# A change to a kernel

A Trainium2 kernel in raw Bass. Each change is traced through the code before it is run; then its result is given, and at the end why.

## The inputs

From the reference program:

~~~python
D_MODEL = 1024
BATCH = 1
SEQ = 256
DEPTH = 2
N_MIXERS = 2
N_ATTN_LAYERS = (DEPTH + 1) // 2
N_GDN_LAYERS = DEPTH // 2
D_FF = 2816
NORM_EPS = 1e-6
ATTN_Q_HEADS = 16
ATTN_KV_HEADS = 4
ATTN_HEAD_DIM = 64
ATTN_GROUP = ATTN_Q_HEADS // ATTN_KV_HEADS
WINDOW = 128
ATTN_BLOCK = 128
ROPE_DIM = ATTN_HEAD_DIM // 4
ROPE_THETA = 500000.0
ATTN_Q_W = ATTN_Q_HEADS * ATTN_HEAD_DIM
ATTN_KV_W = ATTN_KV_HEADS * ATTN_HEAD_DIM
ATTN_IN = ATTN_Q_W + 2 * ATTN_KV_W
GDN_HEADS = 8
GDN_DK = 128
GDN_DV = 128
GDN_CONV = 4
GDN_CHUNK = 64
GDN_QK_W = GDN_HEADS * GDN_DK
GDN_V_W = GDN_HEADS * GDN_DV
GDN_CONV_W = 2 * GDN_QK_W + GDN_V_W
GDN_IN = GDN_CONV_W + GDN_V_W + 2 * GDN_HEADS
kernel_name = "hybrid_swa_sink_gdn_macaron"
_drawn_inputs = setup_inputs
def setup_inputs(seed: int = 0) -> dict:
    key = jax.random.key(seed)
    ks = jax.random.split(key, 24)
    f32 = jnp.float32
    def nrm(k, shape, fan_in):
        return jax.random.normal(k, shape, f32) * (fan_in ** -0.5)
    def gain(k, shape):
        return 1.0 + 0.05 * jax.random.normal(k, shape, f32)
    x = jax.random.normal(ks[0], (BATCH, SEQ, D_MODEL), f32)
    positions = (jnp.arange(SEQ, dtype=jnp.int32)[None, :]
                 + jax.random.randint(ks[1], (BATCH, 1), 0, 4096, dtype=jnp.int32))
    dt = jnp.exp(jax.random.uniform(ks[17], (N_GDN_LAYERS, GDN_HEADS), f32, np.log(1e-3), np.log(1e-1)))
    return {
        "x": x,
        "positions": positions,
        "ffn1_norm": gain(ks[2], (DEPTH, D_MODEL)),
        "ffn1_w_gate_up": nrm(ks[3], (DEPTH, D_MODEL, 2 * D_FF), D_MODEL),
        "ffn1_w_down": nrm(ks[4], (DEPTH, D_FF, D_MODEL), D_FF),
        "mix_norm": gain(ks[5], (DEPTH, D_MODEL)),
        "ffn2_norm": gain(ks[6], (DEPTH, D_MODEL)),
        "ffn2_w_gate_up": nrm(ks[7], (DEPTH, D_MODEL, 2 * D_FF), D_MODEL),
        "ffn2_w_down": nrm(ks[8], (DEPTH, D_FF, D_MODEL), D_FF),
        "attn_w_in": nrm(ks[9], (N_ATTN_LAYERS, D_MODEL, ATTN_IN), D_MODEL),
        "attn_b_in": 0.02 * jax.random.normal(ks[10], (N_ATTN_LAYERS, ATTN_IN), f32),
        "attn_sinks": jax.random.normal(ks[11], (N_ATTN_LAYERS, ATTN_Q_HEADS), f32),
        "attn_w_out": nrm(ks[12], (N_ATTN_LAYERS, ATTN_Q_W, D_MODEL), ATTN_Q_W),
        "attn_b_out": 0.02 * jax.random.normal(ks[13], (N_ATTN_LAYERS, D_MODEL), f32),
        "gdn_w_in": nrm(ks[14], (N_GDN_LAYERS, D_MODEL, GDN_IN), D_MODEL),
        "gdn_conv_w": nrm(ks[15], (N_GDN_LAYERS, GDN_CONV, GDN_CONV_W), GDN_CONV),
        "gdn_A_log": jnp.log(jax.random.uniform(ks[16], (N_GDN_LAYERS, GDN_HEADS), f32, 1.0, 16.0)),
        "gdn_dt_bias": dt + jnp.log(-jnp.expm1(-dt)),
        "gdn_norm_w": gain(ks[18], (N_GDN_LAYERS, GDN_DV)),
        "gdn_w_out": nrm(ks[19], (N_GDN_LAYERS, GDN_V_W, D_MODEL), GDN_V_W),
        "final_norm": gain(ks[20], (D_MODEL,)),
    }
def setup_inputs(seed=0):
    import zlib
    import numpy as np
    out = dict(_drawn_inputs(seed))
    spreads = {}
    factors = {'gdn_norm_w': 2.681}
    for name, (base, spread) in spreads.items():
        noise = np.random.default_rng([zlib.crc32(name.encode()), seed]).standard_normal(out[name].shape)
        drawn = base * np.exp(spread * noise) if base else spread * noise
        out[name] = __import__('jax').numpy.asarray(drawn.astype(out[name].dtype))
    for name, factor in factors.items():
        out[name] = (out[name] * factor).astype(out[name].dtype)
    return out
~~~

## The kernel

This version passes the check below. Parts that the changes do not touch are left out, as marked.

~~~python
from contextlib import ExitStack
import numpy as np
import concourse.bass as bass
from concourse import mybir
ALU = mybir.AluOpType
ACT = mybir.ActivationFunctionType
F32 = mybir.dt.float32
F32R = mybir.dt.float32r
BF16 = mybir.dt.bfloat16
I32 = mybir.dt.int32
AX = mybir.AxisListType.X
P = 128
D = 1024
SEQ = 256
TT = SEQ // P
KT = D // P
DFF = 2816
FC = 256
NCH = DFF // FC
EPS = 1e-6
BANK = 512
UNIT = 2048
RING = 4
HQ, HKV, DH = 16, 4, 64
PAIRS = HQ // 2
ROT = 8
THETA = 500000.0
MASKED = -1e30
GH, DK = 8, 128
HG = 4
NG = GH // HG
CONV = 4
LEVELS = [2, 4, 8, 16, 32, 64]
GU_UNITS = 2 * NCH
DOWN_UNITS = DFF // (2 * P)
FFN_UNITS = GU_UNITS + DOWN_UNITS
ATT_IN_UNITS, OUT_UNITS = 6, D // (2 * P)
GDN_IN_UNITS = 4 * NG * 2
U_FFN = [0] * 4
U_FFN[0] = 0
U_ATT = U_FFN[0] + FFN_UNITS
U_ATT_OUT = U_ATT + ATT_IN_UNITS
U_FFN[1] = U_ATT_OUT + OUT_UNITS
U_FFN[2] = U_FFN[1] + FFN_UNITS
U_GDN = U_FFN[2] + FFN_UNITS
U_GDN_OUT = U_GDN + GDN_IN_UNITS
U_FFN[3] = U_GDN_OUT + OUT_UNITS
U_END = U_FFN[3] + FFN_UNITS
E_FFN, E_ATT, E_GDN = [0, 2, 3, 5], 1, 4
GDN_COLS = [part * D + g * HG * DK for g in range(NG) for part in range(4)]
ATT_COLS = [D, 0, BANK]
A_LOADS = G_LOADS = 4
GATE_G = 7
NORM_ROWS, CONV_ROWS = 2 * 3 * KT, CONV * 3 * D // P
def norm_col(e, kt):
    return (e % 3) * 2 * KT + (e // 3) * KT + kt
def quarters(e):
    if e in (0, E_GDN, 6):
        return [(t, half) for t in range(TT) for half in range(2)]
    return [(t, half) for half in range(2) for t in range(TT)]
RSTD_FFN, RSTD_ATT, RSTD_GDN, RSTD_FINAL = [1, 3, 4, 7], 2, 4, 7
RESIDUAL_UNIT = [U_ATT, U_FFN[1], U_FFN[2], U_GDN, U_FFN[3], U_END]
PHASE_UNIT = [U_FFN[0], U_ATT, U_FFN[1], U_FFN[2], U_GDN, U_FFN[3]]
POOL_UNITS = [U_GDN + 5 + 2 * n for n in range(4 * NG)]
def splits(u):
    by_pool = sum(v <= u for v in POOL_UNITS)
    return by_pool if u in POOL_UNITS else u + 1 - by_pool
ATT_BANKS = [(6, 7), (0, 1), (2, 3)]
HALF_PAIRS = PAIRS // 2
ITEMS = [(t, p) for c in range(2) for t in range(TT) for p in range(c * HALF_PAIRS, (c + 1) * HALF_PAIRS)]
FILLS = [f for i in range(0, len(ITEMS), 2)
         for f in ([(i, i + 1)] if ITEMS[i][0] == 0 else [(i,), (i + 1,)])]
ITEM_FILL = [n for n, items in enumerate(FILLS) for _ in items]
STEPS = len(ITEMS) + 3
PROBS = 4
Q_BIAS_STEP, Q_STEP = 5, 7
Q_FIRST, Q_PARTS = 10, [2, 1, 1, 1, 1]
OUT_FIRST, OUT_PARTS = 12, [1] * 6 + [2]
FIRST_FILLS = 6
Q_FILL = FIRST_FILLS + sum(items[-1] + 2 <= Q_STEP for items in FILLS)
FILL_NO = [FIRST_FILLS + n + (2 if items[-1] + 2 > Q_STEP else 0) for n, items in enumerate(FILLS)]
OUTS = [(c, t) for c in range(2) for t in range(TT)]
OUT_LAST = [max(i for i, (t1, p) in enumerate(ITEMS) if t1 == t and p // HALF_PAIRS == c) for c, t in OUTS]
OUT_PV = [ITEM_FILL[i] + 1 for i in OUT_LAST]
OUT_STEP = [i + 4 for i in OUT_LAST]
CONV_BANKS = [(0, 1), (2, 3), (6, 7)]
R_BANK, KK_BANK, QK_BANK = [2, 3], [6, 2], [7, 3]
Y_BANK, Z_BANK, ZT_BANK = [2, 3], [6, 0], [7, 1]
U_BANK, O_BANK, W_BANK, S_BANK, QS_BANK = [2, 6], [7, 3], 3, 6, 2
RHO, RK = 12, 13
FILL_Q, FILL_K, FILL_A, FILL_X, FILL_AQK, FILL_V, FILL_O, FILLS_G = range(0, 16, 2)
EVACS_G = 10
TWO_PI = 2 * np.pi
TURN = [6.28125, 0.001935302734375, TWO_PI - 6.28125 - 0.001935302734375]
ROUND = 12582912.0
PI_BELOW = 3.1415925
INV_FREQ = THETA ** (-np.arange(0, 2 * ROT, 2, dtype=np.float32) / (2 * ROT))
def build(nc, x, positions, ffn1_norm, ffn1_w_gate_up, ffn1_w_down, mix_norm, ffn2_norm,
# ... lines 99 to 101 left out
    with ctx:
        def sb(name, shape, dt=F32, where=ctx):
            return where.enter_context(nc.sbuf_tensor(name, shape, dt))
        def sem(name):
            return ctx.enter_context(nc.semaphore(name))
        sb("to_grid_0", [P, 96])
        x_sb = sb("x_sb", [P, TT, D])
        xT_hi = sb("xT_hi", [P, KT, SEQ], F32R)
        xT_lo = sb("xT_lo", [P, KT, SEQ], F32R)
        w_raw = [sb(f"w_raw{i}", [P, UNIT]) for i in range(RING)]
        w_hi = [sb(f"w_hi{i}", [P, UNIT], F32R) for i in range(RING)]
        w_lo = [sb(f"w_lo{i}", [P, UNIT], F32R) for i in range(RING)]
        y_sb = sb("y_sb", [P, TT, D])
        ident = sb("ident", [P, P])
        diag_rstd = sb("diag_rstd", [P, TT, P])
        norm_cols = sb("norm_cols", [P, NORM_ROWS])
# ... lines 118 to 160 left out
        with ExitStack() as gdn_mem:
# ... lines 162 to 183 left out
            with ExitStack() as late:
                gU = sb("gU", [P, TT, HG, P], F32, late)
                Lm = [sb(f"Lm{t}", [P, HG, P], F32, late) for t in range(TT)]
                AT = [sb(f"AT{t}", [P, HG, P], F32, late) for t in range(TT)]
                Y = [sb(f"Y{t}", [P, HG, P], F32, late) for t in range(TT)]
                X = [sb(f"X{t}", [P, HG, P], F32, late) for t in range(TT)]
                XT = [sb(f"XT{t}", [P, HG, P], F32, late) for t in range(TT)]
        bank = [ctx.enter_context(nc.psum_tensor(f"bank{i}", [P, BANK], F32)) for i in range(8)]
        ENTER_BANKS = [4, 2]
        ACC = [(6, 7), (0, 1)]
        GATE_UP = [(6, 7), (0, 1), (2, 3)]
        def gu_banks(j):
            return GATE_UP[0] if j == 0 else GATE_UP[1] if j % 2 else GATE_UP[2]
        raw_loaded = [sem(f"raw_loaded{i}") for i in range(RING)]
        first_hi = sem("first_hi")
        first_split = sem("first_split")
        hi_ready = sem("hi_ready")
        split_ready = sem("split_ready")
        pool_split = sem("pool_split")
        unit_done = sem("unit_done")
        x_loaded = [sem(f"x_loaded{t}") for t in range(TT)]
        rows_loaded = sem("rows_loaded")
        conv_loaded = sem("conv_loaded")
        ident_ready = sem("ident_ready")
        cols_psum = sem("cols_psum")
        cols_ready = sem("cols_ready")
# ... lines 210 to 212 left out
        xT_psum = sem("xT_psum")
        xT_hi_ready = sem("xT_hi_ready")
        xT_lo_ready = sem("xT_lo_ready")
# ... lines 216 to 302 left out
        def rounds(eng, f, body):
            if f == 0:
                body(0)
            with eng.Fori(1 if f == 0 else 0, (NCH - 1) // 2) as i:
                body(i)
        def wait_split(eng, u0, i=0):
            if u0 in POOL_UNITS:
                eng.wait_ge(pool_split, splits(u0))
            else:
                eng.wait_ge(split_ready, splits(u0) + 4 * i)
        def block_columns(ap, b, odd):
            return ap.rearrange("p (n h b) -> p n h b", h=2, b=b)[:, :, odd, :]
        def looped(i):
            return not isinstance(i, int)
        block = ctx.enter_context(nc.Block())
        def raw_wait(u0, i):
            return 32 * (u0 // RING + 1) + 32 * i
        @block.sync
        def _(sp):
            def load(u0, i, src):
                if u0 >= RING or looped(i):
                    wait_split(sp, u0 - RING, i)
                for half in range(2):
                    dst, s = src(half)
                    sp.dma_start(dst(w_raw[u0 % RING]), s).then_inc(raw_loaded[u0 % RING], 16)
            def gate_up(u0, i, w, kh, c):
                v = w.rearrange("(h t p) (g c n) -> h g c p t n", h=2, t=4, p=P, g=2, c=NCH)
                load(u0, i, lambda g: (
                    lambda raw: raw[:].rearrange("p (t g n) -> p t g n", t=4, g=2)[:, :, g, :], v[kh, g, c]))
                if u0 == 0:
                    load_x(1)
            def rows(u0, w, d):
                v = w.rearrange("(d t p) n -> d t p n", t=2, p=P)
                load(u0, 0, lambda t: (lambda raw: raw[:, t * D:(t + 1) * D], v[d, t]))
            def columns(u0, w, kh, col):
                v = w.rearrange("(h s t p) n -> h s p t n", h=2, s=2, t=2, p=P)
                load(u0, 0, lambda s: (
                    lambda raw: raw[:, s * D:(s + 1) * D].rearrange("p (t n) -> p t n", t=2),
                    v[kh, s][:, :, col:col + BANK]))
            def ffn(f, w_gu, w_down):
                u = U_FFN[f]
                for kh in range(2):
                    gate_up(u + kh, 0, w_gu, kh, 0)
                def two_chunks(i):
                    for c in range(2):
                        for kh in range(2):
                            gate_up(u + 2 + 2 * c + kh, i, w_gu, kh, 2 * i + 1 + c)
                rounds(sp, f, two_chunks)
                for d in range(DOWN_UNITS):
                    rows(u + GU_UNITS + d, w_down, d)
            def load_x(t):
                sp.dma_start(x_sb[:, t, :], x[0, t * P:(t + 1) * P, :]).then_inc(x_loaded[t], 16)
            load_x(0)
            for n, w in enumerate([ffn1_norm, mix_norm, ffn2_norm]):
                sp.dma_start(norm_rows[n * 2 * KT:(n + 1) * 2 * KT, :],
                             w.rearrange("l (t p) -> (l t) p", p=P)).then_inc(rows_loaded, 16)
            ffn(0, ffn1_w_gate_up[0], ffn1_w_down[0])
            for n, col in enumerate(ATT_COLS):
                for kh in range(2):
                    columns(U_ATT + 2 * n + kh, attn_w_in[0], kh, col)
            for d in range(OUT_UNITS):
                rows(U_ATT_OUT + d, attn_w_out[0], d)
            ffn(1, ffn2_w_gate_up[0], ffn2_w_down[0])
            ffn(2, ffn1_w_gate_up[1], ffn1_w_down[1])
            for n, col in enumerate(GDN_COLS):
                for kh in range(2):
                    columns(U_GDN + 2 * n + kh, gdn_w_in[0], kh, col)
            for d in range(OUT_UNITS):
                rows(U_GDN_OUT + d, gdn_w_out[0], d)
            ffn(3, ffn2_w_gate_up[1], ffn2_w_down[1])
            for t in range(TT):
                for half in range(2):
                    at = slice(half * BANK, (half + 1) * BANK)
                    sp.wait_ge(y_ready, 2 * t + half + 1)
                    sp.dma_start(out[0, t * P:(t + 1) * P, at], y_sb[:, t, at]).then_inc(out_stored, 16)
            sp.wait_ge(out_stored, 16 * 2 * TT)
        @block.gpsimd
        def _(pool):
            steps = [0]
            def after(ins):
                steps[0] += 1
                ins.then_inc(pool_step, 1)
                pool.wait_ge(pool_step, steps[0])
# ... lines 386 to 400 left out
            def rotate(v, t, heads):
                r1, r2 = v[:, :, 0:ROT], v[:, :, ROT:2 * ROT]
                sin, cos = sincos[:, 0, t, 0:heads, :], sincos[:, 1, t, 0:heads, :]
                m = [r[:, 0:heads, :] for r in rot]
                pool.tensor_tensor(m[0], r1, cos, ALU.mult)
                pool.tensor_tensor(m[1], r2, sin, ALU.mult)
                pool.tensor_tensor(m[2], r2, cos, ALU.mult)
                after(pool.tensor_tensor(m[3], r1, sin, ALU.mult))
                pool.tensor_tensor(r1, m[0], m[1], ALU.subtract)
                return pool.tensor_tensor(r2, m[2], m[3], ALU.add)
# ... lines 411 to 454 left out
            def split_lo(u):
                pool.wait_ge(hi_ready, u + 1)
                pool.tensor_tensor(w_lo[u % RING][:], w_raw[u % RING][:], w_hi[u % RING][:].bitcast(F32),
                                   ALU.subtract).then_inc(pool_split, 1)
            def decay_rows(g):
                for t in range(TT):
                    for h in range(HG):
                        z = pool.tensor_scalar(gU[:, t, h, :], upper[:], gates[:, 1, t, HG * g + h:HG * g + h + 1],
                                               None, ALU.mult)
                    z.then_inc(gU_ready, 1)
# ... lines 465 to 486 left out
        def _(act):
            def split_hi(u0, i=0):
                act.wait_ge(raw_loaded[u0 % RING], raw_wait(u0, i))
                if u0 >= RING:
                    act.wait_ge(unit_done, u0 - RING + 1 + 4 * i)
                act.activation(w_hi[u0 % RING][:], w_raw[u0 % RING][:], ACT.Copy).then_inc(hi_ready, 1)
            def square(e, t, src, junk):
                act.activation(junk, src, ACT.Square, accum_out=ssq[:, t:t + 1]).then_inc(ssq_ready, 1)
            def root(n, cols=slice(0, TT)):
                act.wait_ge(inv_ready, n)
                act.activation(rstd[:, cols], inv_ms[:, cols], ACT.Sqrt).then_inc(rstd_ready, 1)
            def enter_hi(e, ns=range(4)):
                for n in ns:
                    t, half = quarters(e)[n]
                    act.wait_ge(xT_psum, 4 * e + n + 1)
                    for j in range(4):
                        kt = 4 * half + j
                        z = act.activation(xT_hi[:, kt, t * P:(t + 1) * P],
                                           bank[ENTER_BANKS[t] + half][:, j * P:(j + 1) * P], ACT.Copy,
                                           scale=norm_cols[:, norm_col(e, kt):norm_col(e, kt) + 1])
                    z.then_inc(xT_hi_ready, 1)
            def hT_hi_part(f, j, i):
                act.wait_ge(hT_psum, NCH * f + j + 1 + 2 * i)
                act.activation(hT_hi[:, bass.ds((j + 2 * i) * BANK, BANK)], bank[4 + j % 2][:],
                               ACT.Copy).then_inc(hT_hi_ready, 1)
            def gate_chunk(f, j, i, before):
                u, c = U_FFN[f] + 2 * j, NCH * f + j
                act.wait_ge(unit_done, u + 2 + 4 * i)
                for t in range(TT):
                    if c >= 2 or looped(i):
                        act.wait_ge(h_ready, 2 * (c - 2) + t + 1 + 4 * i)
                    act.activation(silu_g[j % 2][:, t, :], bank[gu_banks(j)[t]][:, 0:FC], ACT.Silu,
                                   scale=rstd[:, t:t + 1]).then_inc(silu_ready, 1)
                split_hi(u + 4, i)
                if before:
                    hT_hi_part(f, j - 1, i)
                split_hi(u + 5, i)
            def ffn(f):
                e, u = E_FFN[f], U_FFN[f]
                if f == 0:
                    enter_hi(e, range(1, 2))
                    split_hi(1)
                    enter_hi(e, range(2, 4))
                    split_hi(2)
                else:
                    enter_hi(e)
                for t in range(TT):
                    square(e, t, x_sb[:, t, :], y_sb[:, t, :])
                split_hi(u + RING - 1)
                if f == 3:
                    act.wait_ge(unit_done, U_FFN[3])
                    act.dma_start(final_w[:], final_norm.rearrange("(o n) -> o n", o=1).broadcast_to([P, D])
                                  ).then_inc(final_loaded, 16)
                root(RSTD_FFN[f])
                act.wait_ge(rstd_ready, RSTD_FFN[f])
                gate_chunk(f, 0, 0, False)
                if f == 0:
                    act.wait_ge(cols_psum, 2)
                    act.activation(conv_cols[:], bank[5][:, 0:CONV_ROWS], ACT.Copy).then_inc(conv_cols_ready, 1)
                def two_chunks(i):
                    gate_chunk(f, 1, i, True)
                    gate_chunk(f, 2, i, True)
                rounds(act, f, two_chunks)
                for d in range(DOWN_UNITS - 1):
                    if u + GU_UNITS + d + RING < U_END:
                        split_hi(u + GU_UNITS + d + RING)
                    if d == 0:
                        hT_hi_part(f, NCH - 1, 0)
            act.dma_start(conv_rows,
                          gdn_conv_w[0].rearrange("j (t p) -> (j t) p", p=P)).then_inc(conv_loaded, 16)
            act.wait_ge(cols_psum, 1)
            act.activation(norm_cols[:], bank[0][:, 0:NORM_ROWS], ACT.Copy).then_inc(cols_ready, 1)
            act.wait_ge(cols_ready, 1)
            act.wait_ge(raw_loaded[0], raw_wait(0, 0))
            for j in range(4):
                at = slice(j * BANK, (j + 1) * BANK)
                act.activation(w_hi[0][:, at], w_raw[0][:, at], ACT.Copy).then_inc(first_hi if j < 3 else hi_ready, 1)
                if j == 0:
                    enter_hi(0, range(1))
            ffn(0)
            enter_hi(E_ATT)
            act.wait_ge(unit_done, U_ATT)
            act.dma_start(b_in[:], attn_b_in[0:1, :].broadcast_to([P, 3 * BANK])).then_inc(a_loaded, 16)
            act.dma_start(b_out[:], attn_b_out[0:1, :].broadcast_to([P, D])).then_inc(a_loaded, 16)
            act.dma_start(sink[:], attn_sinks[0:1, :].broadcast_to([P, HQ])).then_inc(a_loaded, 16)
# ... lines 572 to 578 left out
            act.activation(sincos[:].rearrange("p s t h r -> p (s t h r)"),
                           ang[:].rearrange("p s t a -> p (s t a)"), ACT.Sin).then_inc(rope_ready, 1)
            def att_evac(f, dst, src):
                act.wait_ge(a_fill, f + 1)
                act.activation(dst, src, ACT.Copy).then_inc(a_evac, 1)
            split_hi(U_ATT + 4)
            split_hi(U_ATT + 5)
# ... lines 586 to 590 left out
            def q_evac(c, f0):
                for t in range(TT):
                    att_evac(f0 + t, qT[:, 4 * c:4 * c + 4, t * P:(t + 1) * P],
                             bank[4 + (f0 + t) % 2][:].rearrange("p (k n) -> p k n", k=4))
# ... lines 595 to 660 left out
            def squares(g, f, row, signal):
                t = f % 2
                act.wait_ge(g_fill, FILLS_G * g + f + 1)
                for h in range(HG):
                    z = act.activation(Lm[t][:, h, :], bank[4 + f % 2][:, h * DK:(h + 1) * DK], ACT.Square,
                                       accum_out=sc[:, row, t, h:h + 1])
                z.then_inc(signal, 1)
            def g_copy(g, f, dst):
                act.wait_ge(g_fill, FILLS_G * g + f + 1)
                act.activation(dst, bank[4 + f % 2][:].rearrange("p (h n) -> p h n", h=HG),
                               ACT.Copy).then_inc(g_evac_act, 1)
            def copy(ready, value, dst, b, signal):
                act.wait_ge(ready, value)
                act.activation(dst, bank[b][:].rearrange("p (h n) -> p h n", h=HG), ACT.Copy).then_inc(signal, 1)
            for g in range(NG):
                def b_and_a():
                    act.wait_ge(ba_psum, 1)
                    act.activation(ba_T[:], bank[6][:, 0:SEQ], ACT.Copy).then_inc(ba_ready, 1)
                def k_squares():
                    for t in range(TT):
                        squares(g, FILL_K + t, 1, kq_ssq)
# ... lines 682 to 736 left out
                for t in range(TT):
                    act.wait_ge(g_fill, FILLS_G * g + FILL_O + t + 1)
                    act.activation(g_oT_hi[:, HG * g:HG * (g + 1), t * P:(t + 1) * P],
                                   bank[4 + t][:].rearrange("p (h n) -> p h n", h=HG),
                                   ACT.Copy).then_inc(o_hi_ready, 1)
            for d in range(OUT_UNITS - 1):
                split_hi(U_GDN_OUT + d + RING)
# ... lines 744 to 750 left out
        def _(dve):
            steps = [0]
            def after(ins):
                steps[0] += 1
                ins.then_inc(vec_step, 1)
                dve.wait_ge(vec_step, steps[0])
            def split_lo(u0, i=0):
                dve.wait_ge(hi_ready, u0 + 1 + 4 * i)
                dve.tensor_tensor(w_lo[u0 % RING][:], w_raw[u0 % RING][:], w_hi[u0 % RING][:].bitcast(F32),
                                  ALU.subtract).then_inc(split_ready, 1)
            def residual(e, n, factor):
                t, half = quarters(e)[n]
                if n < 3:
                    dve.wait_ge(acc_done, 3 * (e - 1) + n + 1)
                else:
                    dve.wait_ge(unit_done, RESIDUAL_UNIT[e - 1])
                dve.scalar_tensor_tensor(x_sb[:, t, half * BANK:(half + 1) * BANK], bank[ACC[t][half]][:],
                                         factor, x_sb[:, t, half * BANK:(half + 1) * BANK],
                                         ALU.mult, ALU.add).then_inc(resid_ready, 1)
            def enter_lo(e, n):
                t, half = quarters(e)[n]
                dve.wait_ge(xT_hi_ready, 4 * e + n + 1)
                for j in range(4):
                    kt = 4 * half + j
                    z = dve.scalar_tensor_tensor(
                        xT_lo[:, kt, t * P:(t + 1) * P], bank[ENTER_BANKS[t] + half][:, j * P:(j + 1) * P],
                        norm_cols[:, norm_col(e, kt):norm_col(e, kt) + 1],
                        xT_hi[:, kt, t * P:(t + 1) * P].bitcast(F32), ALU.mult, ALU.subtract)
                z.then_inc(xT_lo_ready, 1)
            def inverse_rms(count, cols=slice(0, TT)):
                dve.wait_ge(ssq_ready, count)
                after(dve.tensor_scalar(mean_sq[:, cols], ssq[:, cols], 1.0 / D, EPS, ALU.mult, ALU.add))
                dve.reciprocal(inv_ms[:, cols], mean_sq[:, cols]).then_inc(inv_ready, 1)
            def hT_lo_part(f, j, i):
                dve.wait_ge(hT_hi_ready, NCH * f + j + 1 + 2 * i)
                at = bass.ds((j + 2 * i) * BANK, BANK)
                dve.tensor_tensor(hT_lo[:, at], bank[4 + j % 2][:], hT_hi[:, at].bitcast(F32),
                                  ALU.subtract).then_inc(hT_lo_ready, 1)
            def gate_chunk(f, j, i, before):
                u, c = U_FFN[f] + 2 * j, NCH * f + j
# ... lines 791 to 801 left out
            def enter(e, factor, scaled=False):
                if scaled:
                    for t in range(TT):
                        for half in range(2):
                            residual(e, 2 * t + half, factor)
                        inverse_rms(TT * e + t + 1, slice(t, t + 1))
                        dve.wait_ge(rstd_ready, RSTD_GDN + t + 1)
                        dve.tensor_scalar(diag_rstd[:, t, :], ident[:], rstd[:, t:t + 1], None,
                                          ALU.mult).then_inc(diag_ready, 1)
                    for n in range(4):
                        enter_lo(e, n)
                    split_lo(PHASE_UNIT[e] + 2)
                else:
                    if e:
                        for n in range(3):
                            residual(e, n, factor)
                        enter_lo(e, 0)
                    enter_lo(e, 1)
                    if e:
                        residual(e, 3, factor)
                    else:
                        split_lo(1)
                    enter_lo(e, 2)
                    enter_lo(e, 3)
                    split_lo(PHASE_UNIT[e] + 2)
                    inverse_rms(TT * (e + 1))
            def ffn(f, factor):
                u = U_FFN[f]
                enter(E_FFN[f], factor)
                split_lo(u + RING - 1)
                dve.wait_ge(rstd_ready, RSTD_FFN[f])
                gate_chunk(f, 0, 0, False)
                def two_chunks(i):
                    gate_chunk(f, 1, i, True)
                    gate_chunk(f, 2, i, True)
                rounds(dve, f, two_chunks)
                for d in range(DOWN_UNITS - 2):
                    if u + GU_UNITS + d + RING < U_END:
                        split_lo(u + GU_UNITS + d + RING)
                    if d == 0:
                        hT_lo_part(f, NCH - 1, 0)
            dve.wait_ge(cols_ready, 1)
            for j in range(4):
                at = slice(j * BANK, (j + 1) * BANK)
                if j < 3:
                    dve.wait_ge(first_hi, j + 1)
                else:
                    dve.wait_ge(hi_ready, 1)
                dve.tensor_tensor(w_lo[0][:, at], w_raw[0][:, at], w_hi[0][:, at].bitcast(F32),
                                  ALU.subtract).then_inc(first_split if j < 3 else split_ready, 1)
                if j == 0:
                    enter_lo(0, 0)
            ffn(0, None)
            enter(E_ATT, 0.5)
            split_lo(U_ATT + RING - 1)
# ... lines 857 to 872 left out
            after(dve.tensor_scalar(ang[:, 1], ang[:, 1], TWO_PI / 4, None, ALU.add))
            dve.tensor_scalar(ang[:], ang[:], PI_BELOW, -PI_BELOW, ALU.min, ALU.max).then_inc(angle_ready, 1)
            dve.wait_ge(unit_done, U_ATT + 2)
            dve.wait_ge(a_zero, 1)
# ... lines 877 to 886 left out
            def q_bias(c):
                dve.wait_ge(unit_done, U_ATT + 4 + 2 * c)
                for t in range(TT):
                    dve.scalar_tensor_tensor(y_sb[:, t, c * BANK:(c + 1) * BANK], bank[ATT_BANKS[1 + c][t]][:], rstd[:, t:t + 1],
                                             b_in[:, c * BANK:(c + 1) * BANK], ALU.mult,
                                             ALU.add).then_inc(q_biased, 1)
# ... lines 893 to 958 left out
            def gate(ins):
                gsteps[0] += 1
                ins.then_inc(gate_dve, 1)
                return gsteps[0]
            def flat(heads):
                return heads[:].rearrange("p h n -> p (h n)")
            def narrow(b, size):
                return bank[b][:, 0:HG * P // 2].rearrange("p (m b) -> p m b", b=size)
            gsteps = [0]
            for g in range(NG):
# ... lines 969 to 1079 left out
                for t in range(TT):
                    dve.wait_ge(o_hi_ready, 4 + TT * g + t + 1)
                    dst = slice(t * P, (t + 1) * P)
                    dve.tensor_tensor(g_oT_lo[:, HG * g:HG * (g + 1), dst],
                                      bank[4 + t][:].rearrange("p (h n) -> p h n", h=HG),
                                      g_oT_hi[:, HG * g:HG * (g + 1), dst].bitcast(F32),
                                      ALU.subtract).then_inc(o_lo_ready, 1)
            for d in range(OUT_UNITS - 2):
                split_lo(U_GDN_OUT + d + RING)
# ... lines 1089 to 1100 left out
        def _(pe):
            def products(out_ap, a, b, start, stop, **kw):
                pe.matmul(out_ap, a[0], b[0], start=start, stop=False, **kw)
                pe.matmul(out_ap, a[0], b[1], start=False, stop=False, **kw)
                return pe.matmul(out_ap, a[1], b[0], start=False, stop=stop, **kw)
            def xT(kt, t):
                at = slice(t * P, (t + 1) * P)
                return xT_hi[:, kt, at], xT_lo[:, kt, at]
            def ring(u0, at):
                return w_hi[u0 % RING][:, at], w_lo[u0 % RING][:, at]
            def enter(e, n):
                t, half = quarters(e)[n]
                if e == 0:
                    pe.wait_ge(x_loaded[t], 16)
                elif e == E_GDN:
                    pe.wait_ge(diag_ready, t + 1)
                else:
                    pe.wait_ge(resid_ready, 4 * (e - 1) + n + 1)
                for j in range(4):
                    kt = 4 * half + j
                    dst = bank[ENTER_BANKS[t] + half][:, j * P:(j + 1) * P]
                    src = x_sb[:, t, kt * P:(kt + 1) * P]
                    if e == E_GDN:
                        z = pe.matmul(dst, src, diag_rstd[:, t, :], start=True, stop=True)
                    else:
                        z = pe.transpose(dst, src, ident[:])
                z.then_inc(xT_psum, 1)
            def in_unit(u0, i, kh, banks, e=None):
                if u0 or looped(i):
                    wait_split(pe, u0, i)
                for t in range(TT):
                    if e is not None:
                        pe.wait_ge(xT_lo_ready, 4 * e + quarters(e).index((t, kh)) + 1)
                    for j in range(4):
                        if u0 == 0 and not looped(i) and t == 0:
                            if j < 3:
                                pe.wait_ge(first_split, j + 1)
                            else:
                                wait_split(pe, u0)
                        z = products(bank[banks[t]][:], xT(4 * kh + j, t), ring(u0, slice(j * BANK, (j + 1) * BANK)),
                                     start=(kh == 0 and j == 0), stop=(kh == 1 and j == 3))
                        if e == 0 and kh == 0 and t == 0 and j >= 2:
                            enter(e, j)
                    if t == TT - 1:
                        z.then_inc(unit_done, 1)
                    if e and kh == 0:
                        enter(e, 2 + t)
            def gate_chunk(f, j, i):
                u, c = U_FFN[f] + 2 * j, NCH * f + j
                if j and (c >= 2 or looped(i)):
                    pe.wait_ge(h_ready, 2 * (c - 1) + 4 * i)
                for kh in range(2):
                    in_unit(u + kh, i, kh, gu_banks(j), E_FFN[f] if j == 0 else None)
            def h_transposes(f, j, i):
                c = NCH * f + j
                pe.wait_ge(h_ready, 2 * c + 2 + 4 * i)
                for k in range(2):
                    for t in range(TT):
                        z = pe.transpose(bank[4 + j % 2][:, k * SEQ + t * P:k * SEQ + (t + 1) * P],
                                         h_row[j % 2][:, t, k * P:(k + 1) * P], ident[:])
                z.then_inc(hT_psum, 1)
# ... lines 1162 to 1183 left out
            def hT(kt, t):
                at = slice(kt * SEQ + t * P, kt * SEQ + (t + 1) * P)
                return hT_hi[:, at], hT_lo[:, at]
            def ffn(f, e_next):
                gate_chunk(f, 0, 0)
                if f == 0:
                    pe.wait_ge(conv_loaded, 16)
                    pe.transpose(bank[5][:, 0:CONV_ROWS], conv_rows,
                                 ident[0:CONV_ROWS, 0:CONV_ROWS]).then_inc(cols_psum, 1)
                def two_chunks(i):
                    gate_chunk(f, 1, i)
                    h_transposes(f, 0, i)
                    gate_chunk(f, 2, i)
                    h_transposes(f, 1, i)
                rounds(pe, f, two_chunks)
                for d in range(DOWN_UNITS):
                    out_unit(U_FFN[f] + GU_UNITS, d, DOWN_UNITS, hT,
                             lambda kt, t: pe.wait_ge(hT_lo_ready, NCH * f + kt // 2 + 1), e_next)
                    if d == 1:
                        h_transposes(f, NCH - 1, 0)
            pe.wait_ge(ident_ready, 1)
            pe.wait_ge(rows_loaded, 16 * 3)
            pe.transpose(bank[0][:, 0:NORM_ROWS], norm_rows, ident[0:NORM_ROWS, 0:NORM_ROWS]).then_inc(cols_psum, 1)
            for n in range(2):
                enter(0, n)
            ffn(0, E_ATT)
            def a_bank(f):
                if f >= 2:
                    pe.wait_ge(a_evac, f - 1)
                return bank[4 + f % 2]
            def a_fill4(f, sources):
                b = a_bank(f)
                for n, s in enumerate(sources):
                    z = pe.transpose(b[:, n * P:(n + 1) * P], s, ident[:])
                z.then_inc(a_fill, 1)
            def q_part(ms):
                for m in ms:
                    kh, t, j = m // 8, m // 4 % 2, m % 4
                    if m % 8 == 0:
                        wait_split(pe, U_ATT + 4 + kh)
                    z = products(bank[ATT_BANKS[2][t]][:], xT(4 * kh + j, t),
                                 ring(U_ATT + 4 + kh, slice(j * BANK, (j + 1) * BANK)),
                                 start=(kh == 0 and j == 0), stop=(kh == 1 and j == 3))
                    if m % 8 == 7:
                        z.then_inc(unit_done, 1)
            def att_o(kt, t):
                at = slice(t * P, (t + 1) * P)
                return a_oT_hi[:, kt, at], a_oT_lo[:, kt, at]
            def out_part(ms):
                for m in ms:
                    d, half, j = m // 4, m // 2 % 2, m % 2
                    if m == 0:
                        pe.wait_ge(o_lo_ready, 2)
                    if m % 4 == 0:
                        wait_split(pe, U_ATT_OUT + d)
                    products(bank[ACC[1][half]][:], att_o(2 * d + j, 1),
                             ring(U_ATT_OUT + d, slice(j * D + half * BANK, j * D + (half + 1) * BANK)),
                             start=(m % 2 == 0 and d == 0), stop=False)
            def q_fills(c, f):
                for t in range(TT):
                    pe.wait_ge(q_rot, 2 * c + t + 1)
                    a_fill4(f + t, [y_sb[:, t, c * BANK + m * P:c * BANK + (m + 1) * P] for m in range(4)])
# ... lines 1246 to 1337 left out
            def heads(b, a, m, ready=None):
                for h in range(HG):
                    z = pe.matmul(bank[b][:, h * P:(h + 1) * P], a(h), m(h), start=True, stop=True)
                return z
            def half_heads(to, a, m, b, odd):
                for h in range(HG):
                    z = pe.matmul(bank[to][:, h * P // 2:(h + 1) * P // 2].rearrange("p (n b) -> p n b", b=b),
                                  a[:, h, :], block_columns(m[:, h, :], b, odd), start=True, stop=True)
                return z
            def o_transposes(g):
                for t in range(TT):
                    pe.wait_ge(O_final, TT * g + t + 1)
                    g_transposes(g, FILL_O + t, lambda t, h: Lm[t][:, h, :])
# ... lines 1351 to 1454 left out
            def gdn_o(kt, t):
                at = slice(t * P, (t + 1) * P)
                return g_oT_hi[:, kt, at], g_oT_lo[:, kt, at]
# ... lines 1458 to 1464 left out
_INS = ["x", "positions", "ffn1_norm", "ffn1_w_gate_up", "ffn1_w_down", "mix_norm", "ffn2_norm",
# ... lines 1466 to 1468 left out
_OUT = (1, SEQ, D)
def kernel(**inputs):
# ... lines 1471 to 1474 left out
    for name in _INS:
        a = np.ascontiguousarray(inputs[name])
        arrays[f"in_{name}"] = a
        args.append(nc.dram_tensor(f"in_{name}", a.shape, mybir.dt.from_np(a.dtype), kind="ExternalInput").ap())
    args.append(nc.dram_tensor("out_0", _OUT, F32, kind="ExternalOutput").ap())
# ... lines 1480 to 1483 left out
~~~

## The check

Each version is built for the chip and then run in the instruction-level simulator with its race detector on. The run must end, and the outputs must be finite and agree with the reference within bounds. A version can fail by a data race, a semaphore race, a deadlock, NaN or inf, wrong values, a read of memory that it has not written, or a refusal by the build. The simulator fills memory that was never written with NaN and refuses most reads of bytes that still belong to an earlier tile.

## Change 1, to the kernel above

~~~diff
--- before.py
+++ after.py
@@ -21,6 +21,7 @@
 BANK = 512
 UNIT = 2048
 RING = 4
+FIRST = 3
 HQ, HKV, DH = 16, 4, 64
 PAIRS = HQ // 2
 ROT = 8
@@ -55,7 +56,7 @@
 def norm_col(e, kt):
     return (e % 3) * 2 * KT + (e // 3) * KT + kt
 def quarters(e):
-    if e in (0, E_GDN, 6):
+    if e in (E_GDN, 6):
         return [(t, half) for t in range(TT) for half in range(2)]
     return [(t, half) for half in range(2) for t in range(TT)]
 RSTD_FFN, RSTD_ATT, RSTD_GDN, RSTD_FINAL = [1, 3, 4, 7], 2, 4, 7
@@ -190,18 +191,22 @@
                 XT = [sb(f"XT{t}", [P, HG, P], F32, late) for t in range(TT)]
         bank = [ctx.enter_context(nc.psum_tensor(f"bank{i}", [P, BANK], F32)) for i in range(8)]
         ENTER_BANKS = [4, 2]
+        FIRST_BANKS = [4, 0, 1, 3]
         ACC = [(6, 7), (0, 1)]
         GATE_UP = [(6, 7), (0, 1), (2, 3)]
         def gu_banks(j):
             return GATE_UP[0] if j == 0 else GATE_UP[1] if j % 2 else GATE_UP[2]
         raw_loaded = [sem(f"raw_loaded{i}") for i in range(RING)]
+        part_loaded = [[sem(f"part_loaded{u}_{j}") for j in range(4)] for u in range(FIRST)]
         first_hi = sem("first_hi")
         first_split = sem("first_split")
+        part_hi = sem("part_hi")
+        part_split = sem("part_split")
         hi_ready = sem("hi_ready")
         split_ready = sem("split_ready")
         pool_split = sem("pool_split")
         unit_done = sem("unit_done")
-        x_loaded = [sem(f"x_loaded{t}") for t in range(TT)]
+        x_loaded = [[sem(f"x_loaded{t}_{half}") for half in range(2)] for t in range(TT)]
         rows_loaded = sem("rows_loaded")
         conv_loaded = sem("conv_loaded")
         ident_ready = sem("ident_ready")
@@ -316,7 +321,7 @@
             return not isinstance(i, int)
         block = ctx.enter_context(nc.Block())
         def raw_wait(u0, i):
-            return 32 * (u0 // RING + 1) + 32 * i
+            return 32 * (u0 // RING + (0 if u0 % RING < FIRST else 1)) + 32 * i
         @block.sync
         def _(sp):
             def load(u0, i, src):
@@ -329,8 +334,10 @@
                 v = w.rearrange("(h t p) (g c n) -> h g c p t n", h=2, t=4, p=P, g=2, c=NCH)
                 load(u0, i, lambda g: (
                     lambda raw: raw[:].rearrange("p (t g n) -> p t g n", t=4, g=2)[:, :, g, :], v[kh, g, c]))
-                if u0 == 0:
-                    load_x(1)
+            def first_part(u0, j):
+                v = ffn1_w_gate_up[0].rearrange("(h t p) (g c n) -> h t c p g n", h=2, t=4, p=P, g=2, c=NCH)
+                sp.dma_start(w_raw[u0][:, j * BANK:(j + 1) * BANK].rearrange("p (g n) -> p g n", g=2),
+                             v[u0 % 2, j, u0 // 2]).then_inc(part_loaded[u0][j], 16)
             def rows(u0, w, d):
                 v = w.rearrange("(d t p) n -> d t p n", t=2, p=P)
                 load(u0, 0, lambda t: (lambda raw: raw[:, t * D:(t + 1) * D], v[d, t]))
@@ -341,21 +348,34 @@
                     v[kh, s][:, :, col:col + BANK]))
             def ffn(f, w_gu, w_down):
                 u = U_FFN[f]
-                for kh in range(2):
-                    gate_up(u + kh, 0, w_gu, kh, 0)
+                if f:
+                    for kh in range(2):
+                        gate_up(u + kh, 0, w_gu, kh, 0)
                 def two_chunks(i):
                     for c in range(2):
                         for kh in range(2):
-                            gate_up(u + 2 + 2 * c + kh, i, w_gu, kh, 2 * i + 1 + c)
+                            if u + 2 + 2 * c + kh >= FIRST or looped(i):
+                                gate_up(u + 2 + 2 * c + kh, i, w_gu, kh, 2 * i + 1 + c)
                 rounds(sp, f, two_chunks)
                 for d in range(DOWN_UNITS):
                     rows(u + GU_UNITS + d, w_down, d)
-            def load_x(t):
-                sp.dma_start(x_sb[:, t, :], x[0, t * P:(t + 1) * P, :]).then_inc(x_loaded[t], 16)
-            load_x(0)
-            for n, w in enumerate([ffn1_norm, mix_norm, ffn2_norm]):
-                sp.dma_start(norm_rows[n * 2 * KT:(n + 1) * 2 * KT, :],
-                             w.rearrange("l (t p) -> (l t) p", p=P)).then_inc(rows_loaded, 16)
+            def load_x(t, half):
+                at = slice(half * BANK, (half + 1) * BANK)
+                sp.dma_start(x_sb[:, t, at], x[0, t * P:(t + 1) * P, at]).then_inc(x_loaded[t][half], 16)
+            load_x(0, 0)
+            first_part(0, 0)
+            first_part(0, 1)
+            load_x(1, 0)
+            first_part(0, 2)
+            first_part(0, 3)
+            load_x(0, 1)
+            first_part(1, 0)
+            first_part(1, 1)
+            load_x(1, 1)
+            first_part(1, 2)
+            first_part(1, 3)
+            for j in range(4):
+                first_part(2, j)
             ffn(0, ffn1_w_gate_up[0], ffn1_w_down[0])
             for n, col in enumerate(ATT_COLS):
                 for kh in range(2):
@@ -490,6 +510,12 @@
                 if u0 >= RING:
                     act.wait_ge(unit_done, u0 - RING + 1 + 4 * i)
                 act.activation(w_hi[u0 % RING][:], w_raw[u0 % RING][:], ACT.Copy).then_inc(hi_ready, 1)
+            def parts_hi(u0):
+                for j in range(4):
+                    act.wait_ge(part_loaded[u0][j], 16)
+                    at = slice(j * BANK, (j + 1) * BANK)
+                    act.activation(w_hi[u0][:, at], w_raw[u0][:, at], ACT.Copy).then_inc(
+                        part_hi if j < 3 else hi_ready, 1)
             def square(e, t, src, junk):
                 act.activation(junk, src, ACT.Square, accum_out=ssq[:, t:t + 1]).then_inc(ssq_ready, 1)
             def root(n, cols=slice(0, TT)):
@@ -524,10 +550,10 @@
             def ffn(f):
                 e, u = E_FFN[f], U_FFN[f]
                 if f == 0:
-                    enter_hi(e, range(1, 2))
-                    split_hi(1)
-                    enter_hi(e, range(2, 4))
-                    split_hi(2)
+                    enter_hi(e, range(1, 3))
+                    parts_hi(1)
+                    enter_hi(e, range(3, 4))
+                    parts_hi(2)
                 else:
                     enter_hi(e)
                 for t in range(TT):
@@ -552,17 +578,22 @@
                         split_hi(u + GU_UNITS + d + RING)
                     if d == 0:
                         hT_hi_part(f, NCH - 1, 0)
+            for n, w in enumerate([ffn1_norm, mix_norm, ffn2_norm]):
+                act.dma_start(norm_rows[n * 2 * KT:(n + 1) * 2 * KT, :],
+                              w.rearrange("l (t p) -> (l t) p", p=P)).then_inc(rows_loaded, 16)
             act.dma_start(conv_rows,
                           gdn_conv_w[0].rearrange("j (t p) -> (j t) p", p=P)).then_inc(conv_loaded, 16)
             act.wait_ge(cols_psum, 1)
-            act.activation(norm_cols[:], bank[0][:, 0:NORM_ROWS], ACT.Copy).then_inc(cols_ready, 1)
+            act.activation(norm_cols[:], bank[7][:, 0:NORM_ROWS], ACT.Copy).then_inc(cols_ready, 1)
             act.wait_ge(cols_ready, 1)
-            act.wait_ge(raw_loaded[0], raw_wait(0, 0))
+            act.wait_ge(xT_psum, 1)
             for j in range(4):
+                act.activation(xT_hi[:, j, 0:P], bank[FIRST_BANKS[j]][:, 0:P], ACT.Copy,
+                               scale=norm_cols[:, norm_col(0, j):norm_col(0, j) + 1]).then_inc(
+                                   first_hi if j < 3 else xT_hi_ready, 1)
+                act.wait_ge(part_loaded[0][j], 16)
                 at = slice(j * BANK, (j + 1) * BANK)
                 act.activation(w_hi[0][:, at], w_raw[0][:, at], ACT.Copy).then_inc(first_hi if j < 3 else hi_ready, 1)
-                if j == 0:
-                    enter_hi(0, range(1))
             ffn(0)
             enter_hi(E_ATT)
             act.wait_ge(unit_done, U_ATT)
@@ -758,6 +789,15 @@
                 dve.wait_ge(hi_ready, u0 + 1 + 4 * i)
                 dve.tensor_tensor(w_lo[u0 % RING][:], w_raw[u0 % RING][:], w_hi[u0 % RING][:].bitcast(F32),
                                   ALU.subtract).then_inc(split_ready, 1)
+            def parts_lo(u0):
+                for j in range(4):
+                    at = slice(j * BANK, (j + 1) * BANK)
+                    if j < 3:
+                        dve.wait_ge(part_hi, 3 * (u0 - 1) + j + 1)
+                    else:
+                        dve.wait_ge(hi_ready, u0 + 1)
+                    dve.tensor_tensor(w_lo[u0][:, at], w_raw[u0][:, at], w_hi[u0][:, at].bitcast(F32),
+                                      ALU.subtract).then_inc(part_split if j < 3 else split_ready, 1)
             def residual(e, n, factor):
                 t, half = quarters(e)[n]
                 if n < 3:
@@ -816,14 +856,17 @@
                         for n in range(3):
                             residual(e, n, factor)
                         enter_lo(e, 0)
-                    enter_lo(e, 1)
-                    if e:
+                        enter_lo(e, 1)
                         residual(e, 3, factor)
+                        enter_lo(e, 2)
+                        enter_lo(e, 3)
+                        split_lo(PHASE_UNIT[e] + 2)
                     else:
-                        split_lo(1)
-                    enter_lo(e, 2)
-                    enter_lo(e, 3)
-                    split_lo(PHASE_UNIT[e] + 2)
+                        enter_lo(e, 1)
+                        enter_lo(e, 2)
+                        parts_lo(1)
+                        enter_lo(e, 3)
+                        parts_lo(2)
                     inverse_rms(TT * (e + 1))
             def ffn(f, factor):
                 u = U_FFN[f]
@@ -844,13 +887,19 @@
             for j in range(4):
                 at = slice(j * BANK, (j + 1) * BANK)
                 if j < 3:
-                    dve.wait_ge(first_hi, j + 1)
+                    dve.wait_ge(first_hi, 2 * j + 1)
                 else:
+                    dve.wait_ge(xT_hi_ready, 1)
+                z = dve.scalar_tensor_tensor(xT_lo[:, j, 0:P], bank[FIRST_BANKS[j]][:, 0:P],
+                                             norm_cols[:, norm_col(0, j):norm_col(0, j) + 1],
+                                             xT_hi[:, j, 0:P].bitcast(F32), ALU.mult, ALU.subtract)
+                if j < 3:
+                    dve.wait_ge(first_hi, 2 * j + 2)
+                else:
+                    z.then_inc(xT_lo_ready, 1)
                     dve.wait_ge(hi_ready, 1)
                 dve.tensor_tensor(w_lo[0][:, at], w_raw[0][:, at], w_hi[0][:, at].bitcast(F32),
                                   ALU.subtract).then_inc(first_split if j < 3 else split_ready, 1)
-                if j == 0:
-                    enter_lo(0, 0)
             ffn(0, None)
             enter(E_ATT, 0.5)
             split_lo(U_ATT + RING - 1)
@@ -1111,14 +1160,17 @@
             def enter(e, n):
                 t, half = quarters(e)[n]
                 if e == 0:
-                    pe.wait_ge(x_loaded[t], 16)
+                    pe.wait_ge(x_loaded[t][half], 16)
                 elif e == E_GDN:
                     pe.wait_ge(diag_ready, t + 1)
                 else:
                     pe.wait_ge(resid_ready, 4 * (e - 1) + n + 1)
                 for j in range(4):
                     kt = 4 * half + j
-                    dst = bank[ENTER_BANKS[t] + half][:, j * P:(j + 1) * P]
+                    if e == 0 and n == 0:
+                        dst = bank[FIRST_BANKS[j]][:, 0:P]
+                    else:
+                        dst = bank[ENTER_BANKS[t] + half][:, j * P:(j + 1) * P]
                     src = x_sb[:, t, kt * P:(kt + 1) * P]
                     if e == E_GDN:
                         z = pe.matmul(dst, src, diag_rstd[:, t, :], start=True, stop=True)
@@ -1126,21 +1178,24 @@
                         z = pe.transpose(dst, src, ident[:])
                 z.then_inc(xT_psum, 1)
             def in_unit(u0, i, kh, banks, e=None):
-                if u0 or looped(i):
+                by_parts = u0 < FIRST and not looped(i)
+                if not by_parts:
                     wait_split(pe, u0, i)
                 for t in range(TT):
-                    if e is not None:
+                    if e is not None and (e or kh or t):
                         pe.wait_ge(xT_lo_ready, 4 * e + quarters(e).index((t, kh)) + 1)
                     for j in range(4):
-                        if u0 == 0 and not looped(i) and t == 0:
-                            if j < 3:
+                        if by_parts and t == 0:
+                            if j < 3 and u0 == 0:
                                 pe.wait_ge(first_split, j + 1)
+                            elif j < 3:
+                                pe.wait_ge(part_split, 3 * (u0 - 1) + j + 1)
                             else:
                                 wait_split(pe, u0)
                         z = products(bank[banks[t]][:], xT(4 * kh + j, t), ring(u0, slice(j * BANK, (j + 1) * BANK)),
                                      start=(kh == 0 and j == 0), stop=(kh == 1 and j == 3))
-                        if e == 0 and kh == 0 and t == 0 and j >= 2:
-                            enter(e, j)
+                        if e == 0 and kh == 0 and t == 0 and j != 1:
+                            enter(e, max(j, 1))
                     if t == TT - 1:
                         z.then_inc(unit_done, 1)
                     if e and kh == 0:
@@ -1201,11 +1256,15 @@
                              lambda kt, t: pe.wait_ge(hT_lo_ready, NCH * f + kt // 2 + 1), e_next)
                     if d == 1:
                         h_transposes(f, NCH - 1, 0)
+            def warm(count):
+                for n in range(count):
+                    pe.transpose(bank[5][:, 0:P], ident[:], ident[:])
             pe.wait_ge(ident_ready, 1)
+            warm(14)
             pe.wait_ge(rows_loaded, 16 * 3)
-            pe.transpose(bank[0][:, 0:NORM_ROWS], norm_rows, ident[0:NORM_ROWS, 0:NORM_ROWS]).then_inc(cols_psum, 1)
-            for n in range(2):
-                enter(0, n)
+            pe.transpose(bank[7][:, 0:NORM_ROWS], norm_rows, ident[0:NORM_ROWS, 0:NORM_ROWS]).then_inc(cols_psum, 1)
+            enter(0, 0)
+            warm(6)
             ffn(0, E_ATT)
             def a_bank(f):
                 if f >= 2:
~~~

### Trace

1. The hunks in order.
 - `FIRST = 3` is added, and `quarters(0)` becomes (0,0),(1,0),(0,1),(1,1).
 - `FIRST_BANKS = [4, 0, 1, 3]` is added, with 12 `part_loaded` semaphores, `part_hi` and `part_split`. `x_loaded` becomes 2x2.
 - `raw_wait` drops one load for slots 0 to 2.
 - SP gets `first_part`, skips units 0 to 2 in `ffn(0)`, and loads x by halves. The norm rows move to the ACT queue.
 - ACT gets `parts_hi`, a new order in `ffn(0)`, norm columns from bank 7, and a prologue mixing xT_hi with w_hi[0].
 - DVE gets `parts_lo`, a reordered `enter(0)`, and a prologue mixing xT_lo with w_lo[0].
 - PE changes `enter`, `in_unit` (`by_parts`) and the prologue, and adds `warm` on bank 5.

2. Do the parts land where units 0 to 2 belong? `v[u0 % 2, j, u0 // 2]` has axes h,t,c. Unit 0 is h=0,c=0; unit 1 is h=1,c=0; unit 2 is h=0,c=1. The old call for unit 2 was `gate_up(2, 0, w, 0, 1)`, so kh=0, chunk 1. The destination is columns j*512 + g*256 + n, which is the old "p (t g n)" layout with t=j. Both sides are [128, 2, 256]. The bytes agree.

3. Are units loaded once, and do the counts fit? At i=0 the guard gives 2 >= 3 false, so unit 2 is skipped and 3, 4, 5 are loaded. The loop starts at i=1, with `looped(i)` true, and loads 6 to 9. Slot 0: unit 4 brings `raw_loaded[0]` to 32, and `raw_wait(4,0)` = 32; unit 8 gives 64, and the formula gives 64. Slot 2: unit 6 gives 32, asked 32; unit 10 is `split_hi(6, 1)` = 64, which is its second counted load. Slot 3: unit 3 asks 32 and unit 7 asks 64, as loaded. For later phases both sides shift by one load for ever. Closed.

4. Can a reload overwrite raw parts still being read? SP waits `wait_split(sp, 0)` = 1 before unit 4. That increment is on the DVE j=3 subtraction, and DVE is a strict FIFO by the Trainium skill's TensorE page, so parts 0 to 2 were finished earlier; each followed ACT's copy of the same part. In the loop, unit 6 uses splits(-2) + 4 = 3, the count after `parts_lo(2)`. No gap.

5. ACT prologue against DVE prologue. ACT raises `first_hi` to 1 (xT_hi j=0), 2 (w_hi j=0), 3, 4, 5, 6, then `xT_hi_ready` 1 and `hi_ready` 1. DVE waits `2 * j + 1` = 1, 3, 5 before xT_lo and `2 * j + 2` = 2, 4, 6 before w_lo, then `xT_hi_ready` 1 and `hi_ready` 1. `z.then_inc(xT_lo_ready, 1)` fires once, at j=3. norm_cols is covered by `cols_ready` on both engines, and w_raw[0] by `part_loaded[0][j]` before each copy.

6. PE drops the first `xT_lo_ready` wait by `(e or kh or t)`. What protects xT_lo[:, 0, 0:P]? PE waits `first_split` 1, raised by the w_lo j=0 subtraction issued after the xT_lo j=0 operation in the same FIFO. DVE had itself waited for ACT's xT_hi and w_hi. For j=1, 2 the values are 2 and 3; for j=3 `wait_split` asks 1. At t=1, parts 0 to 3 are all covered already. The removed wait has a replacement for every j.

7. Are all quarters transposed, in order? `enter(0, 0)` comes from the prologue. In unit 0, t=0: j=0 calls `enter(0, 1)`, j=1 nothing, j=2 `enter(0, 2)`, j=3 `enter(0, 3)`. `xT_psum` runs 1, 2, 3, 4. The following waits are (1,0) at index 1, needing 2; (0,1) needing 3; (1,1) needing 4. DVE produces 1 in its prologue, then 2, 3, and 4 after `parts_lo(1)`.

8. Part counters: ACT gives `part_hi` 1 to 3 for unit 1 and 4 to 6 for unit 2, each unit's last part going to `hi_ready` (2, 3). DVE waits `3 * (u0 - 1) + j + 1`, hence 1 to 3 and 4 to 6. `part_split` and PE use the same arithmetic. `split_ready` becomes 2 and 3, so `split_lo(3)` follows at 4. In loop trips `by_parts` is false and PE waits 3 + 4i for base unit 2.

9. Is there a cycle? ACT needs `xT_psum` 2 and 3 before `parts_hi(1)`. PE emits those after `first_split` 1 and 3, which need only the ACT prologue. `xT_psum` 4 follows `split_ready` 1, also prologue. ACT's quarter 3 then follows `parts_hi(1)`, which waits only for DMAs. DVE takes quarter 1, quarter 2, unit 1, quarter 3, unit 2, the same order as ACT. PE unit 1 t=0 needs `xT_lo_ready` 3 and `part_split`, neither dependent on unit 1. It advances.

10. PSUM banks. Quarter 0 puts 128 columns into each of banks 4, 0, 1, 3. Quarter (1,0) goes to bank 2, (0,1) to 5, (1,1) to 3. Does the write to bank 3 meet the readers of FIRST_BANKS[3]? PE issues it after `wait_split(pe, 0)`, which follows DVE's bank 3 read, and that follows ACT's through `xT_hi_ready` 1. ACT and DVE never share one of these banks at once, since DVE waits for ACT's copy and ACT moves to another bank. Ordered.

11. Bank 7 now holds the norm transpose. ACT reads it before `cols_ready`; PE next writes bank 7 at t=1, after `first_split` and `wait_split`, both downstream of `cols_ready`. Its first product has start=True, which clears the bank's bits. Bank 6 accumulates while transposes hit banks 2, 5, 3; the skill's PSUM page confines a clear to one bank, so the sum survives. Chunk 1 takes banks 0 and 1 after all prologue reads.

12. `warm` writes bank 5 from ident after `ident_ready`: fp32 input, fp32 PSUM output, 128 columns. The second warm precedes `enter(0, 2)` on PE, and matmuls complete in program order. Nobody reads bank 5 before `xT_psum` 3. The conv transpose reaches it only after `xT_lo_ready` 4.

13. x halves: each PE `enter` waits its own `x_loaded[t][half]`. ACT's `square` reads full rows, but only after `xT_psum` 4, hence after all four loads. DVE's later residuals follow too. No printed use of the old index form remains.

14. Norm rows on ACT: three DMAs give `rows_loaded` 48, and PE waits for 48, the full total. They are issued before ACT's first wait. The lines that place norm_rows and conv_rows are left out; in the printed lines ACT and DVE still write no compute result before norm_rows has been transposed, and the writes preceding the conv read are the same set as before.

15. Build limits: SBUF does not grow. Sixteen semaphores are added to a left-out total; the printed ones are below the 256 on the core, of which some are reserved. For e > 0 the DVE `enter` order is unchanged line by line.

16. Forecast: no fault was found. The riskiest access is PE's read of the first xT_hi and xT_lo pieces without `xT_lo_ready`; it is closed by `pe.wait_ge(first_split, j + 1)` and `wait_split(pe, u0)`. Next is the bank 3 reuse, closed by the same unit 0 wait. Only the left-out lines carry some residual risk.

Verdict before the run: it passes the check (chance of passing: 90 in 100).

### Result

The version passed the check. It also gave the right result on a Trainium2 chip.

## Why change 1 passed

A near version failed with a data race:

~~~text
PsumBankConflict: PSUM bank conflict (core 0): DVE READ(bank4) and the earlier Activation READ(bank4) both use PSUM bank 4, partitions 0-31, and nothing orders them: the earlier instruction is Activation instruction #12 and engine DVE is only synchronized with Activation instructions through #6.
Prior Instruction I-791 : ACT Activation out=[dt.float32r@xT_hi_set+768:[[2048, 128], [1, 128]]] in=[dt.float32@bank4_set+384:[[512, 128], [1, 128]], 0, dt.float32@norm_cols_set+3:[[48, 128], [1, 1]], 0] func=ActivationFunctionType.Copy  update:S[xT_hi_ready]++1
[cut]
~~~

From that version to this one:

~~~diff
--- before.py
+++ after.py
@@ -192,4 +192,5 @@
         bank = [ctx.enter_context(nc.psum_tensor(f"bank{i}", [P, BANK], F32)) for i in range(8)]
         ENTER_BANKS = [4, 2]
+        FIRST_BANKS = [4, 0, 1, 3]
         ACC = [(6, 7), (0, 1)]
         GATE_UP = [(6, 7), (0, 1), (2, 3)]
@@ -584,9 +585,9 @@
                           gdn_conv_w[0].rearrange("j (t p) -> (j t) p", p=P)).then_inc(conv_loaded, 16)
             act.wait_ge(cols_psum, 1)
-            act.activation(norm_cols[:], bank[0][:, 0:NORM_ROWS], ACT.Copy).then_inc(cols_ready, 1)
+            act.activation(norm_cols[:], bank[7][:, 0:NORM_ROWS], ACT.Copy).then_inc(cols_ready, 1)
             act.wait_ge(cols_ready, 1)
             act.wait_ge(xT_psum, 1)
             for j in range(4):
-                act.activation(xT_hi[:, j, 0:P], bank[ENTER_BANKS[0]][:, j * P:(j + 1) * P], ACT.Copy,
+                act.activation(xT_hi[:, j, 0:P], bank[FIRST_BANKS[j]][:, 0:P], ACT.Copy,
                                scale=norm_cols[:, norm_col(0, j):norm_col(0, j) + 1]).then_inc(
                                    first_hi if j < 3 else xT_hi_ready, 1)
@@ -890,5 +891,5 @@
                 else:
                     dve.wait_ge(xT_hi_ready, 1)
-                z = dve.scalar_tensor_tensor(xT_lo[:, j, 0:P], bank[ENTER_BANKS[0]][:, j * P:(j + 1) * P],
+                z = dve.scalar_tensor_tensor(xT_lo[:, j, 0:P], bank[FIRST_BANKS[j]][:, 0:P],
                                              norm_cols[:, norm_col(0, j):norm_col(0, j) + 1],
                                              xT_hi[:, j, 0:P].bitcast(F32), ALU.mult, ALU.subtract)
@@ -1167,5 +1168,8 @@
                 for j in range(4):
                     kt = 4 * half + j
-                    dst = bank[ENTER_BANKS[t] + half][:, j * P:(j + 1) * P]
+                    if e == 0 and n == 0:
+                        dst = bank[FIRST_BANKS[j]][:, 0:P]
+                    else:
+                        dst = bank[ENTER_BANKS[t] + half][:, j * P:(j + 1) * P]
                     src = x_sb[:, t, kt * P:(kt + 1) * P]
                     if e == E_GDN:
@@ -1259,5 +1263,5 @@
             warm(14)
             pe.wait_ge(rows_loaded, 16 * 3)
-            pe.transpose(bank[0][:, 0:NORM_ROWS], norm_rows, ident[0:NORM_ROWS, 0:NORM_ROWS]).then_inc(cols_psum, 1)
+            pe.transpose(bank[7][:, 0:NORM_ROWS], norm_rows, ident[0:NORM_ROWS, 0:NORM_ROWS]).then_inc(cols_psum, 1)
             enter(0, 0)
             warm(6)
~~~

The tightest place is the first quarter, where ACT and DVE now alternate piece by piece. DVE waits `first_hi` at `2 * j + 1` (for j=3, `xT_hi_ready` at 1) before reading piece j, so it follows ACT's read of that piece. Nothing makes ACT wait for DVE before piece j + 1.

`FIRST_BANKS = [4, 0, 1, 3]` keeps this safe: ACT's later pieces lie in other banks. In the near version all four pieces were columns of bank 4. The message names ACT's read at `bank4_set+384`, with `norm_cols_set+3`, which is piece j=3. It is unordered with a DVE read of bank 4, likely that of an earlier piece. Disjoint columns do not help: by the Trainium skill's PSUM page, two engines collide per bank and 32-partition quadrant, reads included.

Spreading the pieces puts one in bank 0, so the norm transpose moves to `bank[7]`. Otherwise PE's `enter(0, 0)` could write bank 0 while ACT still copies norm columns from it, since no printed PE wait separates them (that mix was not run). PE's reuse of bank 3 for quarter (1,1) follows `wait_split(pe, 0)`, hence DVE's bank 3 read. The original kernel was protected by one `xT_hi_ready` increment after all four ACT copies, which `enter_lo(0, 0)` awaited.

The trace in hindsight. Step 10 decided it: "DVE waits for ACT's copy and ACT moves to another bank" is the protection whose absence the near version's message shows. Step 5 supplied the counts, 1, 3, 5 and 2, 4, 6, and they recount correctly. Step 16 ranked the missing `xT_lo_ready` wait as riskiest, though the near run points to the bank sharing of step 10. Step 11 covered bank 7's later rewrite but did not say why the norm transpose had to leave bank 0. Step 14 touched left-out placement of `norm_rows` and `conv_rows`, and step 15 a left-out semaphore total; the passing result settles both doubts for this build and check.

To carry over. When a hand-over between ACT and DVE is cut into pieces signalled one by one, check whether the producer's next piece shares a PSUM bank with the piece the consumer is reading, even at other columns and even if both only read. When pieces move to new banks, check the earlier users of those banks too.
